# A change to a kernel

A Trainium2 kernel in Tile. Each change is traced through the code before it is run; then its result is given, and at the end why.

## The inputs

From the reference program:

~~~python
D_MODEL = 2048
BATCH = 1
SEQ = 256
DEPTH = 1
DEC_BATCH = 8
DEC_SEQ = 1
PAST_LEN = 2048
PAGE_SIZE = 128
HEAD_DIM = 128
NSA_HEADS = 8
NSA_KV_HEADS = 2
NSA_GROUP = NSA_HEADS // NSA_KV_HEADS
NSA_WIDTH = NSA_HEADS * HEAD_DIM
NSA_KV_WIDTH = NSA_KV_HEADS * HEAD_DIM
CMP_LEN = 32
CMP_STRIDE = 16
CMP_R = CMP_LEN // CMP_STRIDE
CMP_HIDDEN = 128
SEL_BLOCK = 64
SEL_TOPK = 16
N_LOCAL_SEL = 2
WINDOW = 512
Q_BLOCK = 128
FORCE_SCORE = 1e4
ALIBI_MAX = 8.0
GDN_HEADS = 8
GDN_DK = 128
GDN_DV = 128
GDN_QK_WIDTH = GDN_HEADS * GDN_DK
GDN_V_WIDTH = GDN_HEADS * GDN_DV
GDN_CONV_CH = 2 * GDN_QK_WIDTH + GDN_V_WIDTH
CONV_W = 4
GDN_CHUNK = 64
EPS = 1e-6
SCALE = HEAD_DIM ** -0.5
SPLITS = (NSA_WIDTH, 2 * NSA_KV_WIDTH, 2 * NSA_KV_WIDTH, 2 * NSA_KV_WIDTH, 3 * NSA_HEADS, NSA_WIDTH,
          GDN_CONV_CH, GDN_HEADS, GDN_HEADS, GDN_V_WIDTH, D_MODEL, D_MODEL)
IN_WIDTH = sum(SPLITS)
kernel_name = "nsa_gated_deltanet_parallel_hybrid_step"
~~~

The reference program's inputs, by name, type and shape:

~~~text
x_prompt: float32 [1, 256, 2048]
x_sample: float32 [8, 1, 2048]
cache_cmp_kv: float32 [1, 160, 128, 2, 2, 128]
cache_slc_kv: float32 [1, 160, 128, 2, 2, 128]
state_win_kv: float32 [1, 8, 512, 2, 2, 128]
state_gdn_S: float32 [1, 8, 8, 128, 128]
state_gdn_conv: float32 [1, 8, 3, 3072]
page_table: int32 [8, 16]
norm_w: float32 [1, 2048]
w_in: float32 [1, 2048, 11816]
q_norm_w: float32 [1, 128]
k_norm_cmp_w: float32 [1, 128]
k_norm_slc_w: float32 [1, 128]
k_norm_win_w: float32 [1, 128]
cmp_w1_k: float32 [1, 2, 16, 128, 128]
cmp_b1_k: float32 [1, 128]
cmp_w2_k: float32 [1, 128, 128]
cmp_w1_v: float32 [1, 2, 16, 128, 128]
cmp_b1_v: float32 [1, 128]
cmp_w2_v: float32 [1, 128, 128]
conv_w: float32 [1, 4, 3072]
a_log: float32 [1, 8]
dt_bias: float32 [1, 8]
gdn_norm_w: float32 [1, 128]
w_pa: float32 [1, 1024, 2048]
w_pb: float32 [1, 1024, 2048]
w_o: float32 [1, 2048, 2048]
~~~

## The kernel

This version passes the check below. Parts that the changes do not touch are left out, as marked.

~~~python
import math
import numpy as np
import concourse.bacc as _bacc
import concourse.bass as bass
import concourse.tile as tile
from concourse import mybir
from concourse.bass_utils import run_bass_kernel_spmd
F32 = mybir.dt.float32
F32R = mybir.dt.float32r
I32 = mybir.dt.int32
AF = mybir.ActivationFunctionType
ALU = mybir.AluOpType
AX = mybir.AxisListType
PSUM = bass.MemoryType.PSUM
DRAM = bass.MemoryType.DRAM
TP = 256
NB = 8
TT = TP + NB
KC = 16
NPG = 16
EPS = 1e-6
SCALE = 128 ** -0.5
BIG = 1e30
NCMP = 127
PAST = 2048
ORDER = "kgkkgkgkkkkkgkkkkkgkkkkkkkkkkGzzggzzgggGGgzzzGzggppppppGpppggppppppgpZZZGZGGZZZZGGGGGGGGPPPPPPPPPPPPPPPP"
class Cols:
    def __init__(self):
        self.at, self.n, self.parts = {}, 0, []
    def add(self, name, a):
        a = np.asarray(a, np.float32)
        a = a.reshape(a.shape[0], -1)
        full = np.zeros((128, a.shape[1]), np.float32)
        full[: a.shape[0]] = a
        self.at[name] = (self.n, a.shape[1])
        self.n += a.shape[1]
        self.parts.append(full)
    def array(self):
        return np.ascontiguousarray(np.concatenate(self.parts, axis=1))
def decode_rows():
    p = np.arange(128)
    i, r = (p % 32) // 4, p % 4
    return 2 * (i % 4) + p // 64, (p // 32) % 2, r, i < 4
def shape_constants():
# ... lines 45 to 61 left out
    c.add("slp", np.broadcast_to(np.tile(slope, 2) / SCALE, (128, 16)))
# ... lines 63 to 90 left out
CST = shape_constants()
# ... lines 92 to 94 left out
PRM = {}
def prm_layout():
    n = 0
    for name, w in (("nw", 16), ("qw", 1), ("kcw", 1), ("b1k", 1), ("b1v", 1), ("gnw", 1), ("alog", 1), ("dtb", 1),
                    ("cw", 96), ("w2k", 128), ("w2v", 128), ("ksw", 128), ("kww", 128)):
        PRM[name] = (n, w)
        n += w
    return n
NPRM = prm_layout()
OUTS = {
# ... lines 105 to 116 left out
UNITS = ([("kvc", j, 1024 + 128 * j) for j in range(4)] + [("q", j, 128 * j) for j in range(8)]
# ... lines 118 to 121 left out
WIN_AT = {(k, j): i for i, (k, j, _) in enumerate(UNITS)}
def program(tc, A):
    nc = tc.nc
    V, S, T, G, SP = nc.vector, nc.scalar, nc.tensor, nc.gpsimd, nc.sync
    ctxs = []
    def pool(name, bufs=1, space=None):
        p = tc.tile_pool(name=name, bufs=bufs, space=space) if space is not None else tc.tile_pool(name=name, bufs=bufs)
        ctxs.append(p)
        return p.__enter__()
    NS = 13
    cp = pool("cp")
    st = pool("st")
    s8 = pool("s8", bufs=NS)
    tp = pool("tp")
    ps_acc = pool("ps_acc", bufs=2, space=PSUM)
    ps_s = pool("ps_s", bufs=2, space=PSUM)
    ps_b = pool("ps_b", bufs=2, space=PSUM)
# ... lines 139 to 143 left out
    def slot(name, shape, dt=F32):
        return s8.tile(shape, dt, tag="s8", name=name)
    def psb(name):
        return ps_s.tile([128, 512], F32, tag="ps", name=name)
    def psc(name):
        return ps_b.tile([128, 512], F32, tag="pb", name=name)
    def psl(name):
        return ps_l.tile([128, 512], F32, tag="pl", name=name)
    PGD, PG, PV = psl, psc, psb
    cst = cp.tile([128, CST.n], F32, name="cst")
    prm = cp.tile([128, NPRM], F32, name="prm")
    ptf = cp.tile([1, NB * NPG], I32, name="ptf")
    pt16 = cp.tile([16, NPG], I32, name="pt16")
    SP.dma_start(ptf, A["ptflat"])
    def C(name, parts=128):
        o, n = C0[name]
        return cst[0:parts, o:o + n]
    def P(name):
        o, n = PRM[name]
        return prm[:, o:o + n]
    ident, ones = C("ident"), C("ones")
    def tr(out, in_):
        n = in_.shape[0]
        T.transpose(out, in_, ident[0:n, 0:n])
    def mm(out, lhsT, rhs, start=True, stop=True, **k):
        T.matmul(out, lhsT, rhs, start=start, stop=stop, **k)
    NA = 5
    def rqk(k, shape):
        return {"tag": "a", "bufs": NA} if math.prod(shape[1:]) > 64 else {"tag": k}
    def rsq(dst, src, sc, ep, shape):
        key = "x".join(map(str, shape[1:]))
        x_ = tp.tile(shape, F32, name="rqx", **rqk("rqx" + key, shape))
        i_ = tp.tile(shape, I32, name="rqi", **rqk("rqi" + key, shape))
        a_ = tp.tile(shape, F32, name="rqa", **rqk("rqa" + key, shape))
        V.tensor_scalar(x_, src, sc, ep, ALU.mult, ALU.add)
        V.tensor_scalar(i_, x_.bitcast(I32), 1, None, ALU.logical_shift_right)
        V.tensor_scalar(dst.bitcast(I32), i_, -1.0, 1597463007.0, ALU.mult, ALU.add)
        for _ in range(3):
            V.tensor_mul(a_, dst, dst)
            V.scalar_tensor_tensor(a_, a_, -0.5, x_, ALU.mult, ALU.mult)
            V.scalar_tensor_tensor(dst, a_, 1.5, dst, ALU.add, ALU.mult)
    xh = st.tile([128, KC, TT], F32R, name="xh", tag="xh")
    xl = st.tile([128, KC, TT], F32R, name="xl", tag="xl")
    hb = cp.tile([128, 2], F32, name="hb")
    rkc = cp.tile([128, 16], F32, name="rkc")
    kcTp = cp.tile([128, 2, 15], F32, name="kcTp")
    vcp = cp.tile([15, 2, 128], F32, name="vcp")
    ssq = cp.tile([128, 2, 8], F32, name="ssq")
    rqs = cp.tile([128, 2, 8], F32, name="rqs")
    srq = cp.tile([128, 2, 8], F32, name="srq")
    qd = cp.tile([128, 2, NB, 4], F32, name="qd")
    knT = cp.tile([128, 2, 2, NB], F32, name="knT")
    sm = cp.tile([128, TT], F32, name="sm")
    smt = cp.tile([128, 2, 72], F32, name="smt")
    gd = cp.tile([128, 64], F32, name="gd")
    grow = cp.tile([128, 2], F32, name="grow")
    acc2 = cp.tile([128, 128], F32, name="acc2")
    cd = cp.tile([128, 24, 3, NB], F32, name="cd")
    cpo = cp.tile([128, 24, 3], F32, name="cpo")
    qss = cp.tile([128, 2, 8], F32, name="qss")
    beh = cp.tile([128, 2, 8], F32, name="beh")
    oD = cp.tile([128, 64], F32, name="oD")
    warm = tp.tile([128, 1], F32, name="warm", tag="na")
# ... lines 207 to 209 left out
    def tick():
        for g in list(active):
            if rest[id(g)] > 1:
                rest[id(g)] -= 1
                continue
            try:
                rest[id(g)] = next(g) or 1
            except StopIteration:
                active.remove(g)
    def start(g):
        active.append(g)
        rest[id(g)] = 1
        return g
    L = {}
    done = {}
    def mark(k):
        done[k] = done.get(k, 0) + 1
    def wait(k, n=1):
        while done.get(k, 0) < n:
            yield
    def g_xnorm():
        G.dma_start(prm, A["prm"])
        V.tensor_scalar(hb[:, 0:1], P("b1k"), 0.5, None, ALU.mult)
        V.tensor_scalar(hb[:, 1:2], P("b1v"), 0.5, None, ALU.mult)
        yield 7
        G.dma_start(cst, A["cst"])
        G.dma_start(pt16[0:8, :], A["pt"])
        G.dma_start(pt16[8:16, :], A["pt"])
        yield 30
        xt = [slot("xt", [128, 8, TT]) for _ in range(2)]
        for i in range(2):
            SP.dma_start(xt[i], A["xT"][:, 8 * i:8 * i + 8, :])
        sq = slot("xsq", [128, 8, TT])
        a2 = [tp.tile([128, TT], F32, name="xa", tag="a", bufs=NA) for _ in range(2)]
        for i in range(2):
            S.activation(sq, xt[i], AF.Square)
            V.tensor_reduce(a2[i], sq.rearrange("p k t -> p t k"), AX.X, ALU.add)
        V.tensor_add(a2[0], a2[0], a2[1])
        yield 5
        pt = psb("xss")
        mm(pt[:, 0:TT], ones, a2[0])
        rx = tp.tile([128, TT], F32, name="rx", tag="a", bufs=NA)
        rsq(rx, pt[:, 0:TT], 1.0 / 2048, EPS, [128, TT])
        yield 9
        for i in range(2):
            for k in range(8):
                kk = 8 * i + k
                V.scalar_tensor_tensor(xt[i][:, k, :], xt[i][:, k, :], P("nw")[:, kk:kk + 1], rx, ALU.mult, ALU.mult)
                if k % 2:
                    yield 12
                if k % 4 == 3:
                    S.activation(xh[:, kk - 3:kk + 1, :], xt[i][:, k - 3:k + 1], AF.Copy)
                    V.tensor_sub(xl[:, kk - 3:kk + 1, :], xt[i][:, k - 3:k + 1], xh[:, kk - 3:kk + 1, :])
                    mark("x")
                    yield 6
    def three(ps, wh, wl, h, l, start, stop, n):
        mm(ps[:, 0:n], wh, h, start=start, stop=False)
        mm(ps[:, 0:n], wh, l, start=False, stop=False)
        mm(ps[:, 0:n], wl, h, start=False, stop=stop)
    class W:
        def __init__(self, src, kc0, unit, first, last, cols=128, operand=None, evac=None):
            self.__dict__.update(locals())
        def load(self):
            self.raw = st.tile([128, 8, self.cols], F32, name="raw", tag="raw", bufs=3)
            SP.dma_start(self.raw, self.src)
        def split(self):
            self.hi = st.tile([128, 8, self.cols], F32R, name="hi", tag="hi", bufs=3)
            self.lo = st.tile([128, 8, self.cols], F32R, name="lo", tag="lo", bufs=3)
            S.activation(self.hi, self.raw, AF.Copy)
            V.tensor_sub(self.lo, self.raw, self.hi)
        def mms(self, part):
            u = self.unit
            if self.first and part == 0:
                u["ps"] = ps_acc.tile([128, 512], F32, tag="acc", name="acc")
            if not self.operand:
                while done.get("x", 0) < (self.kc0 + 4 * part) // 4 + 1:
                    tick()
            h, l = self.operand() if self.operand else (xh, xl)
            for k in range(4 * part, 4 * part + 4):
                three(u["ps"][0:self.cols], self.hi[:, k, :], self.lo[:, k, :], h[:, self.kc0 + k, :],
                      l[:, self.kc0 + k, :], self.first and k == 0, self.last and k == 7, TT)
            if self.last and self.evac and part:
                self.evac(u["ps"])
    w1h, w1l = {}, {}
    class W1:
        def __init__(self, kv, q):
            self.kv, self.q = kv, q
        def load(self):
            self.raw = st.tile([128, 8, 128], F32, name="raw", tag="raw", bufs=3)
            SP.dma_start(self.raw, A["w1"][self.kv, self.q])
        def split(self):
            kv, q = self.kv, self.q
            if q % 2 == 0:
                w1h[kv, q // 2] = s8.tile([128, 8, 2, 128], F32R, tag="s8", name="w1h")
                w1l[kv, q // 2] = s8.tile([128, 8, 2, 128], F32R, tag="s8", name="w1l")
            sl = slice(4 * (q % 2), 4 * (q % 2) + 4)
            h = w1h[kv, q // 2][:, sl].rearrange("p s r e -> p (s r) e")
            l = w1l[kv, q // 2][:, sl].rearrange("p s r e -> p (s r) e")
            S.activation(h, self.raw, AF.Copy)
            V.tensor_sub(l, self.raw, h)
        def mms(self, part):
            pass
    rawc = {}
    def load_pages(kv, b, part):
        if b >= NB:
            kv, b = kv + 1, b - NB
        if kv > 1:
            return
        if part % 2 == 0:
            rawc.setdefault((kv, b), []).append(slot("rawc", [128, 8, 16, 8, 2]))
        src = A["ccmp"].rearrange("k (n d) f -> k n d f", d=128)
        for j in range(4 * part, 4 * part + 4):
            e = (SP, G, S)[j % 3] if kv + b == 0 else (SP, G)[j % 2]
            r = e.value_load(ptf[0:1, b * NPG + j:b * NPG + j + 1], min_val=0, max_val=159)
            e.dma_start(rawc[kv, b][j // 8][:, j % 8].rearrange("p s c g -> p (s c g)"),
                        src[kv, bass.ds(r, 1)].rearrange("o d f -> (o d) f"))
    acc_c = {}
    class CQ:
        def __init__(self, kv, b, s0, s1, prompt):
            self.__dict__.update(locals())
        def load(self):
            if self.s0 + self.kv + self.b == 0:
                for part in range(4):
                    load_pages(0, 0, part)
        def split(self):
            kv, b, s0, s1 = self.kv, self.b, self.s0, self.s1
            n = 256 + 32 * self.prompt
            self.hi = st.tile([128, s1 - s0, n], F32R, name="hi", tag="hi", bufs=3)
            self.lo = st.tile([128, s1 - s0, n], F32R, name="lo", tag="lo", bufs=3)
            for ph in range(2):
                src = rawc[kv, b][ph][:, :, s0:s1].rearrange("p n s c g -> p s n (c g)")
                h = self.hi[:, :, 128 * ph:128 * ph + 128].rearrange("p s (n c) -> p s n c", n=8)
                l = self.lo[:, :, 128 * ph:128 * ph + 128].rearrange("p s (n c) -> p s n c", n=8)
                S.activation(h, src, AF.Copy)
                V.tensor_sub(l, src, h)
            if self.prompt:
                h = self.hi[:, :, 256:].rearrange("p s (c g) -> p s g c", g=2)
                l = self.lo[:, :, 256:].rearrange("p s (c g) -> p s g c", g=2)
                for g in range(2):
                    src = L["kvc"][:, 2 * kv + g, 0:TP].rearrange("p (c s) -> p s c", s=16)[:, s0:s1]
                    S.activation(h[:, :, g], src, AF.Copy)
                    V.tensor_sub(l[:, :, g], src, h[:, :, g])
        def mms(self, part):
            kv, b = self.kv, self.b
            mid = (self.s0 + self.s1) // 2
            if self.s0 == 0 and part == 0:
                acc_c[0] = ps_acc.tile([128, 512], F32, tag="acc", name="acc")
            ps = acc_c[0]
            n = 254 + 32 * self.prompt
            for s in range(mid, self.s1) if part else range(self.s0, mid):
                h, l = self.hi[:, s - self.s0], self.lo[:, s - self.s0]
                for r in range(2):
                    a, c = w1h[kv, s // 8][:, s % 8, r, :], w1l[kv, s // 8][:, s % 8, r, :]
                    three(ps, a, c, h[:, 2 * r:2 * r + n], l[:, 2 * r:2 * r + n],
                          s == 0 and r == 0, s == 15 and r == 1, n)
            if self.s1 == 16 and part:
                if self.prompt:
                    start(g_cmp_fin(kv, None, ps[:, 256:286], 30))
                start(g_cmp_fin(kv, b, ps, 254))
    def g_cmp_fin(kv, b, ps, n):
        nn = n // 2
        y = tp.tile([128, 254], F32, name="cy", tag="a", bufs=NA)
        t = tp.tile([128, 254], F32, name="ct", tag="a", bufs=NA)
        hs = tp.tile([128, 254], F32, name="chs", tag="a", bufs=NA)
        S.activation(y[:, :n], ps[:, :n], AF.Identity, bias=P("b1v" if kv else "b1k"))
        S.activation(t[:, :n], ps[:, :n], AF.Tanh, bias=hb[:, kv:kv + 1], scale=0.5)
        V.scalar_tensor_tensor(hs[:, :n], t[:, :n], 1.0, y[:, :n], ALU.add, ALU.mult)
        hg = hs[:, :n].rearrange("p (c g) -> p g c", g=2)
        yield 4
        p2 = psb("cf")
        if kv == 0:
            mm(p2[:, :n], P("w2k"), hs[:, :n])
            kg = p2[:, :n].rearrange("p (c g) -> p g c", g=2)
            sq = tp.tile([128, 2, 127], F32, name="csq", tag="a", bufs=NA)
            if b is None:
                S.activation(kcTp, kg, AF.Copy)
            else:
                S.activation(L["kcT"][:, b], kg, AF.Copy, scale=P("kcw"))
            S.activation(sq[:, :, :nn], kg, AF.Square)
            yield 8
            p3 = psb("cf")
            if b is None:
                for g in range(2):
                    mm(p3[:, 16 * g:16 * g + 15], ones, sq[:, g, :nn])
                rk = tp.tile([128, 2, 15], F32, name="rk15", tag="rk15")
                rsq(rk, p3[:, 0:32].rearrange("p (g c) -> p g c", g=2)[:, :, 0:15], 1.0 / 128, 4 * EPS, [128, 2, 15])
                V.tensor_mul(kcTp, kcTp, rk)
                V.tensor_scalar(kcTp, kcTp, P("kcw"), P("qw"), ALU.mult, ALU.mult)
            else:
                for g in range(2):
                    mm(p3[0:127, g:g + 1], sq[:, g, :], ones[:, 0:1])
                V.tensor_copy(rkc.rearrange("p (g b) -> p g b", g=2)[0:127, :, b], p3[0:127, 0:2])
                if b == NB - 1:
                    rk = tp.tile([128, 16], F32, name="rk2", tag="rk2")
                    rsq(rk[0:127], rkc[0:127], 1.0 / 128, 4 * EPS, [127, 16])
                    V.tensor_scalar(rkc[0:127], rk[0:127], SCALE, None, ALU.mult)
        else:
            for g in range(2):
                mm(p2[0:nn, 128 * g:128 * g + 128], hg[:, g, :], P("w2v"))
            if "vc" not in L:
                L["vc"] = slot("vc", [128, NB, 2, 128])
            dst = vcp if b is None else L["vc"][0:127, b]
            S.activation(dst, p2[0:nn, 0:256].rearrange("p (g d) -> p g d", g=2), AF.Copy, scale=0.5)
        mark("cp" if b is None else "cd")
    def ev_kvc(j):
        def f(ps):
            if j == 0:
                L["kvc"] = slot("kvc", [128, 4, TT])
            S.activation(L["kvc"][:, j, :], ps[:, 0:TT], AF.Copy)
            if j == 3:
                G.dma_start(A["o_kvc"], L["kvc"])
        return f
    def ev_q(j):
        def f(ps):
            if j == 0:
                L["qT"] = slot("qT", [128, 8, TT])
            S.activation(L["qT"][:, j, :], ps[:, 0:TT], AF.Copy)
            start(g_qstat(j))
        return f
    def g_qstat(h):
        yield
        pt = psb("qtr")
        jk = tp.tile([128, 128], F32, name="jk", tag="jk")
# ... lines 433 to 436 left out
        if h == 7:
# ... lines 438 to 445 left out
            sq = tp.tile([128, 8, NB], F32, name="qsq", tag="qsq")
# ... lines 447 to 450 left out
            rd = tp.tile([128, 64], F32, name="qrd", tag="qrd")
# ... lines 452 to 468 left out
    def ev_kv(w, j):
        def f(ps):
            if "vt" not in L:
                kk = slot("kTa", [128, 2112])
                kn = slot("kn", [128, 2048])
                L["vt"] = kk[:, 1054:2078].rearrange("p (w t g d) -> p w t g d", w=2, t=2, g=2)
                L["kn"] = kn[:, 0:1024].rearrange("p (w t g d) -> p w t g d", w=2, t=2, g=2)
                L["kTa"] = [kk[:, 0:542].rearrange("p (g n) -> p g n", g=2), kk[:, 542:1054].rearrange("p (g n) -> p g n", g=2)]
                V.tensor_copy(L["kTa"][0][:, :, 0:15], kcTp)
                L["kvd"] = kn[0:NB, 1024:2048].rearrange("p (w k g d) -> p w k g d", w=2, k=2, g=2)
            raw = tp.tile([128, TT], F32, name="kvraw", tag="a", bufs=NA)
            S.activation(raw, ps[:, 0:TT], AF.Copy)
            start(g_kv(w, j // 2, j % 2, raw))
        return f
    def g_kv(w, kv, g, raw):
        pt = psb("kvtr")
        for t in range(2):
            tr(pt[:, 128 * t:128 * t + 128], raw[:, 128 * t:128 * t + 128])
        tr(pt[0:NB, 256:384], raw[:, TP:TT])
        nat = L["vt" if kv else "kn"][:, w, :, g, :]
        natd = L["kvd"][:, w, kv, g, :]
# ... lines 490 to 493 left out
        else:
            jk = tp.tile([128, 128], F32, name="jk", tag="jk")
            s3 = tp.tile([128, 3], F32, name="s3", tag="s3")
            r3 = tp.tile([128, 3], F32, name="r3", tag="r3")
# ... lines 498 to 523 left out
    def ev_small(ps):
        start(g_small(ps))
    def g_small(ps):
        V.memset(sm, 0.0)
        t1 = tp.tile([128, TT], F32, name="sm1", tag="a", bufs=NA)
        t2 = tp.tile([128, TT], F32, name="sm2", tag="a", bufs=NA)
        na = tp.tile([128, 1], F32, name="na", tag="na")
# ... lines 531 to 536 left out
        S.activation(t1[q], t1[q], AF.Exp, scale=-1.0)
        S.activation(na[q], P("alog")[q], AF.Exp)
        S.activation(t2[q], t1[q], AF.Ln, bias=1.0)
# ... lines 540 to 546 left out
        x = tp.tile([24, 6, NB, 4], F32, name="gx", tag="a", bufs=NA)
# ... lines 548 to 552 left out
        xp = tp.tile([24, 2, 2, 2, 32], F32, name="gxp", tag="a", bufs=NA)
# ... lines 554 to 562 left out
    def diag(ps, dst, g):
        d = dst[:, 32 * g:32 * g + 32].rearrange("p (b r) -> p b r", r=4)
        return [(d[:, 0:7], ps[:, 0:476].rearrange("p (b c) -> p b c", c=68)[:, :, 32 * g:32 * g + 4], slice(0, 7)),
                (d[:, 7:8], ps[:, 476 + 32 * g:480 + 32 * g].unsqueeze(1), slice(7, 8))]
    def g_dec_cmp():
# ... lines 568 to 570 left out
        SCm = tp.tile([128, 64], F32, name="dcs", tag="dcs")
        E = tp.tile([64, 128], F32, name="dce", tag="zz", bufs=2)
        PT = tp.tile([128, 64], F32, name="dcp", tag="dcp")
        m1 = tp.tile([64, 4], F32, name="dcm", tag="dcm")
# ... lines 575 to 593 left out
        PR = tp.tile([128, 16], F32, name="dpr", tag="dpr")
# ... lines 595 to 606 left out
        imp = tp.tile([16, 32], F32, name="imp", tag="imp")
# ... lines 608 to 618 left out
        rank = tp.tile([16, 32], F32, name="rank", tag="rank")
        V.tensor_reduce(rank[:, 0:30], sa[:, 0], AX.X, ALU.add)
        pf = tp.tile([16, 16], F32, name="pf", tag="pf")
        pb = tp.tile([16, 16, 2], F32, name="pb", tag="pb")
# ... lines 623 to 630 left out
        vb = tp.tile([16, 2, 16], F32, name="vbl", tag="vbl")
# ... lines 632 to 641 left out
        vt = tp.tile([16, 2, 16], F32, name="vt", tag="vt")
# ... lines 643 to 648 left out
        fx = tp.tile([120, 16], F32, name="fx", tag="fx")
        idx = cp.tile([120, 16], I32, name="idx")
# ... lines 651 to 654 left out
        sb_ = cp.tile([128, 16], F32, name="sbias")
# ... lines 656 to 660 left out
    def new_token(w):
        yield from wait("q")
        pr = tp.tile([128, 128], F32, name="ntp", tag="a", bufs=NA)
        V.memset(pr, 0.0)
        for c in range(2):
            o = lambda t: t[:, 64 * c:64 * c + 64].rearrange("p (g x) -> p g x", g=2)[:, :, 0:16].rearrange(
                "p g (i r) -> p g i r", r=4)
            V.tensor_tensor(o(pr), o(L["qdp"]), knT[:, w].rearrange("p g (i c) -> p c g i", c=2)[:, c, :, :, None]
# ... lines 669 to 675 left out
        sn = tp.tile([128, 8], F32, name="ntm", tag=f"ntm{w}")
        ve = tp.tile([128, 128], F32, name="ntv", tag=f"ntv{w}")
# ... lines 678 to 686 left out
        S.activation(sc, sc, AF.Exp, bias=sn[:, 2:3], accum_out=sn[:, 3:4])
# ... lines 688 to 697 left out
    def scores(out, sc, bias):
        n = sc.shape[-1] // len(out)
        for k, ps in enumerate(out):
            V.scalar_tensor_tensor(sc[:, n * k:n * k + n], ps[:, 0:n], SCALE, bias[:, n * k:n * k + n], ALU.mult, ALU.add)
    def qk(ps, i, keys):
        for j in range(4):
            x = keys(j // 2, j % 2)
            mm(ps[32 * j:32 * j + 32, 0:x.shape[-1]], L["qm"][:, j, i, :], x, start=i == 0, stop=i == 3)
    def pt_rows(name, sc, nt, np_):
        P_ = slot(name, [128, 8, 128])
        for t0 in range(0, nt, 4):
            pt = psb("ptr")
            for t in range(4):
                tr(pt[0:np_, 128 * t:128 * t + 128], sc[:, np_ * (t0 + t):np_ * (t0 + t) + np_])
            S.activation(P_[0:np_, t0:t0 + 4, :], pt[0:np_, :].rearrange("p (t c) -> p t c", t=4), AF.Copy)
        return P_
    def pv_part(po, P_, np_, b, ts, nt, val):
        o = 128 * (b % 4)
        for t in ts:
            for g in range(2):
                j, c = 2 * g + t % 2, 2 * (b % 2) + g
                mm(po[32 * j:32 * j + 32, o:o + 128], P_[0:np_, t, 32 * c:32 * c + 32], val(g, t), start=t < 2, stop=t >= nt - 2)
    def pv_take(po, w, b):
        if b % 4 == 3:
            S.activation(L["X", w][:, b - 3:b + 1, :], po.rearrange("p (b d) -> p b d", b=4), AF.Copy)
    def g_dec_win():
# ... lines 724 to 726 left out
        ps = ps_l.tile([128, 512], F32, tag="pl", name="wsc")
        yield from wait(("nt", 1))
        kr = {}
        def load_k(bp):
            w = slot("wk", [128, 2, 2, 513])
            for bl in range(2):
                b = 2 * bp + bl
                SP.dma_start(w[:, bl, :, 0:512], A["winK"][b])
                V.tensor_copy(w[:, bl, :, 512], knT[:, 1, :, b])
                G.dma_start(A["o_wk"][b], w[:, bl, :, 1:513])
            kr[bp] = w
        vr = {}
        def load_v(bp):
            w = slot("wv", [128, 2, 4, 256])
            for bl in range(2):
                b = 2 * bp + bl
                SP.dma_start(w[:, bl], A["winV"][b])
                o = A["o_wv"][b]
                G.dma_start(o[0:127, :], w[1:128, bl, 0, :])
                G.dma_start(o[127:511, :].rearrange("(t p) f -> p t f", p=128), w[:, bl, 1:4, :])
            vr[bp] = w
        load_k(0)
        yield 3
        for bp in range(4):
# ... lines 751 to 754 left out
            yield 3
            qk(ps, bp, lambda bl, g: kr[bp][:, bl, g, 0:512])
        bb = slot("wb", [128, 2, 512])
        V.tensor_tensor(bb[:, 0].rearrange("p (n m) -> p n m", m=64), C("wrow")[:, :, None].to_broadcast([128, 8, 64]),
# ... lines 759 to 765 left out
        P_ = pt_rows("wP", sc, 4, 128)
        L["X", 1] = slot("X1", [128, NB, 128])
        for b in range(NB):
            if b % 2 == 0 and b < 6:
                load_v(b // 2 + 1)
            if b % 4 == 0:
                po = PV("pvo")
            if b % 2 == 0:
                yield 2
            pv_part(po, P_, 128, b, range(4), 4, lambda g, t: vr[b // 2][:, b % 2, t, 128 * g:128 * g + 128])
            pv_take(po, 1, b)
        yield 5
        pt = psb("smo")
        o = pt[:, 0:64].rearrange("p (g b r) -> p g b r", g=2, b=NB)
        gx = C("gath").rearrange("p (g b r) -> p g b r", g=2, b=NB)
        mm(pt[:, 0:64], acc2, C("perm"), start=True, stop=False)
        for w in range(2):
            for b in range(NB):
                mm(o[:, :, b, :], L["X", w][:, b, :], gx[:, :, b, :], start=False, stop=w * b == 7)
        V.tensor_add(oD, oD, pt[:, 0:64])
        del L["X", 0], L["X", 1]
        mark("oD")
    def g_dec_slc():
        yield from wait("idx")
        yield from wait(("kv", 0), 4)
        ps = [ps_l.tile([128, 512], F32, tag="pl", name="gsc") for _ in range(2)]
        yield from wait(("nt", 0))
        def gather(name, src, b):
            w = slot(name, [128, 2, 8, 128])
            for g in range(2):
                G.indirect_dma_start(out=w[0:120, g].rearrange("p t d -> p (t d)"), out_offset=None, in_=A[src],
                                     in_offset=bass.IndirectOffsetOnAxis(
                                         ap=L["idx"][:, g * 8 + b:g * 8 + b + 1], axis=0))
            return w
        GP, VP = 1, 1
# ... lines 801 to 804 left out
        for b in range(NB):
# ... lines 806 to 810 left out
            for g in range(2):
                for half in range(2):
                    pt = psb("gtr")
                    for t in range(4):
                        tr(pt[:, 120 * t:120 * t + 120], kr[b][0:120, g, 4 * half + t, :])
                    o = kt[b % 2][:, g, 480 * half:480 * half + 480]
                    if half:
                        V.tensor_copy(o, pt[:, 0:480])
                    else:
# ... lines 820 to 822 left out
            if b % 2:
                yield 2
                for half in range(2):
                    qk(ps[half], b // 2, lambda bl, g: kt[bl][:, g, 480 * half:480 * half + 480])
        bb = slot("sb", [128, 2, 960])
        V.tensor_tensor(bb[:, 0].rearrange("p (t n m) -> p t n m", t=8, n=15),
# ... lines 829 to 836 left out
        P_ = pt_rows("sP", sc, 8, 120)
        L["X", 0] = slot("X0", [128, NB, 128])
        yield 2
        for b in range(NB):
# ... lines 841 to 844 left out
            yield 2
            pv_part(po, P_, 120, b, range(8), 8, lambda g, t: vr[b][0:120, g, t, :])
            pv_take(po, 0, b)
            vr[b] = None
        yield
        mark("slc")
    def g_attn():
# ... lines 852 to 858 left out
        z = tp.tile([128, 2, 8, 15], F32, name="pz", tag="pz")
        m = tp.tile([128, 16], F32, name="pm", tag="pm")
        den = tp.tile([128, 16], F32, name="pd", tag="pd")
        b15 = C("base15").rearrange("p (t n) -> p t n", t=2)
        yield 5
        def cmp_soft(g):
            hs = slice(4 * g, 4 * g + 4)
            zg = z[:, :, hs, :]
            v = lambda a: a.rearrange("p (t h) -> p t h", t=2)[:, :, hs]
            mg, dg = v(m), v(den)
            wide = lambda a: a[:, :, :, None].to_broadcast([128, 2, 4, 15])
            V.tensor_reduce(mg, zg, AX.X, ALU.max)
            V.tensor_scalar(mg, mg, -1e20, None, ALU.max)
# ... lines 872 to 879 left out
        def qk_soft(g, w, r):
# ... lines 881 to 886 left out
            zz = tp.tile([128, 384], F32, name="zz", tag="zz", bufs=2)
            mx = tp.tile([128, 2], F32, name="mx", tag="mx", bufs=2)
            dn = tp.tile([128, 2], F32, name="dn", tag="dn", bufs=2)
# ... lines 890 to 904 left out
            for t, (a, b) in enumerate(tt):
                S.activation(zz[:, a:b], zz[:, a:b], AF.Copy, scale=dn[:, t:t + 1])
            if w == 0 and r == 3:
                cmp_soft(g)
            return zz
        at = {}
        def transp(g, w, r, zz):
            if r == 0:
                at[w] = slot("PTt", [128, 4, 4, 128])
            if r == 3:
                p2 = psc("pct")
                for i in range(4):
                    tr(p2[0:15, 128 * i:128 * i + 128], z[:, w, 4 * g + i, :])
                S.activation(at[w][0:15, 3], p2[0:15, :].rearrange("p (a q) -> p a q", a=4), AF.Copy)
            p2 = psc("pst")
            for i in range(3):
                tr(p2[:, 128 * i:128 * i + 128], zz[:, 128 * i:128 * i + 128])
            S.activation(at[w][:, 0:3, r, :], p2[:, 0:384].rearrange("p (a q) -> p a q", a=3), AF.Copy)
        def pv(g):
            pf = [at[w][:, 0:3].rearrange("p a r q -> p a (r q)") for w in range(2)]
            for t in range(2):
                po = psc("po")
                mm(po, vcp[:, g, :], at[t][0:15, 3].rearrange("p r q -> p (r q)"), start=True, stop=False)
                for w in range(2):
                    mm(po, vt[:, w, 0, g, :], pf[w][:, t], start=False, stop=t == 0 and w == 1)
                    if t == 1:
                        mm(po, vt[:, w, 1, g, :], pf[w][:, 2], start=False, stop=w == 1)
                S.activation(oA[:, 4 * g:4 * g + 4, 128 * t:128 * t + 128], po.rearrange("p (r q) -> p r q", r=4), AF.Copy)
        steps = [(g, w, r) for g in range(2) for r in range(4) for w in range(2)]
        zs = {}
        for i in range(len(steps) + 3):
            if i >= 3 and steps[i - 3][1:] == (1, 3):
                pv(steps[i - 3][0])
            if 2 <= i < len(steps) + 2:
# ... lines 939 to 964 left out
    def g_conv(j):
        k, h = j // 8, j % 8
        r = L["qkv", k]
        a = tp.tile([128, 256], F32, name="ca", tag="cv", bufs=2)
        th = tp.tile([128, 256], F32, name="cth", tag="cv2", bufs=2)
# ... lines 970 to 973 left out
        S.activation(th, a, AF.Tanh, scale=0.5)
# ... lines 975 to 983 left out
        elif k == 0:
            sq = tp.tile([128, 256], F32, name="qsq2", tag="cv2", bufs=2)
# ... lines 986 to 991 left out
            if h == 7:
                t = tp.tile([128, 2, 8], F32, name="qst", tag="qst")
                rsq(t, qss, 1.0, 4 * EPS, [128, 2, 8])
                V.tensor_scalar(qss, t, SCALE, None, ALU.mult)
        elif h % 2:
# ... lines 997 to 1001 left out
            jk = tp.tile([128, 128], F32, name="jk", tag="jk")
            s2 = tp.tile([128, 2, 2], F32, name="cs2", tag="cs2")
            r2 = tp.tile([128, 2, 2], F32, name="cr2", tag="cr2")
# ... lines 1005 to 1018 left out
    def g_gdn():
# ... lines 1020 to 1025 left out
        dec = tp.tile([128, 2, 8], F32, name="dec", tag="dec")
        kds = tp.tile([128, 2, 8], F32, name="kds", tag="kds")
        bed = tp.tile([128, 2, 8], F32, name="bed", tag="bed")
        edl = tp.tile([128, 8, 2], F32, name="edl", tag="edl")
# ... lines 1030 to 1042 left out
        for h in range(9):
            if h < 8:
# ... lines 1045 to 1047 left out
                er = tp.tile([128, 256], F32, name="er", tag="a", bufs=NA)
                S.activation(er, pr[:, 0:256], AF.Exp)
                l1 = tp.tile([128, 2, 128], F32, name="l1", tag="a", bufs=NA)
                l2 = tp.tile([128, 2, 128], F32, name="l2", tag="a", bufs=NA)
# ... lines 1052 to 1076 left out
        ad = dp.tile([8, 16, 16, 16], F32, name="ad")
        td = dp.tile([2, 8, 16, 16, 16], F32, name="td")
# ... lines 1079 to 1081 left out
        U = slot("U", [128, 2, 8, 128])
        prod = slot("prod", [128, 1536])
        TI = prod[:, 1024:1536].rearrange("p (h j) -> p h j", j=32)
# ... lines 1085 to 1107 left out
        quads = [(t, hg) for t in range(2) for hg in range(2)]
        def first(w, t, hg):
            p1 = PG("inv")
            for hh in range(4):
# ... lines 1112 to 1127 left out
        def second(w, t, hg, p1):
            n = 64 if w == 64 else 128
            P1 = tp.tile([128, 256], F32, name="P1", tag="a", bufs=NA)
            S.activation(P1[0:n], p1[0:n, 0:256], AF.Copy)
            if w == 64:
                T1 = tp.tile([128, 256], F32, name="T1", tag="a", bufs=NA)
                S.activation(T1[0:64], p1[0:64, 256:512], AF.Copy)
                inv = lambda pr, h: T1[0:64, 64 * (h % 4):64 * (h % 4) + 64]
            elif w == 32:
                for c in range(2):
# ... lines 1138 to 1140 left out
            if w < 64:
                inv = lambda pr, h: TI[pr, 8 * t + h, :]
            return P1, inv
        def third(w, t, hg, P1, inv):
            p2 = PG("inv")
            nc_ = 64 // w
            for hh in range(4):
                for c in range(nc_):
                    pr = slice(2 * w * c, 2 * w * c + max(w, 32))
                    o = 64 * hh + w * c
                    mm(p2[pr, o:o + w], inv(pr, 4 * hg + hh), P1[pr, o:o + w])
            for c in range(nc_):
                pr = slice(2 * w * c, 2 * w * c + w)
                V.tensor_scalar(U[pr, t, 4 * hg:4 * hg + 4, 2 * w * c + w:2 * w * c + 2 * w],
                                p2[pr, 0:256].rearrange("p (h c j) -> p h c j", h=4, c=nc_)[:, :, c, :], -1.0, None, ALU.mult)
        for w in (16, 32, 64):
            held = None
            for q in range(5):
                if q < 4:
                    p1 = first(w, *quads[q])
                    yield 3
                if held:
# ... lines 1163 to 1169 left out
        for h in range(8):
            kb = tp.tile([128, 2, 128], F32, name="kbe", tag="a", bufs=NA)
# ... lines 1172 to 1186 left out
        for t in range(2):
# ... lines 1188 to 1198 left out
            for hg in range(2):
# ... lines 1200 to 1206 left out
                for hh in range(4):
                    h = 4 * hg + hh
                    if t:
                        mm(po[:, 128 * hh:128 * hh + 128], qTg[:, h, tok], Sg[:, h, :], start=True, stop=False)
                    mm(po[:, 128 * hh:128 * hh + 128], aT[:, t, h, :], vn[:, h, :], start=t == 0, stop=True)
                yield
# ... lines 1213 to 1224 left out
        so = tp.tile([128, 2, 8], F32, name="so", tag="so")
        ro = tp.tile([128, 2, 8], F32, name="ro", tag="ro")
        jk = tp.tile([128, 128], F32, name="jk", tag="jk")
# ... lines 1228 to 1246 left out
    def g_gdn_dec():
        yield from wait("conv", 24)
        states = {}
        def state(b0):
            states[b0] = slot("sst", [128, 2, 8, 128])
            S.dma_start(states[b0], A["stS"][b0 // 2])
# ... lines 1253 to 1256 left out
        cv = tp.tile([128, 24, NB], F32, name="dcv", tag="a", bufs=NA)
        th = tp.tile([128, 24, NB], F32, name="dth", tag="a", bufs=NA)
# ... lines 1259 to 1266 left out
        S.activation(th, cv, AF.Tanh, scale=0.5)
        V.scalar_tensor_tensor(cv, th, 1.0, cv, ALU.add, ALU.mult)
        sq = tp.tile([128, 16, NB], F32, name="dsq", tag="dsq", bufs=2)
        S.activation(sq, cv[:, 0:16], AF.Square)
        x = tp.tile([72, 2, 64], F32, name="dx", tag="dsq", bufs=2)
        V.memset(x, 0.0)
        eg8 = tp.tile([128, NB], F32, name="eg8", tag="eg8")
        S.activation(eg8[32:40], sm[32:40, TP:TT], AF.Exp)
        for i, src in enumerate((eg8[32:40], sm[64:72, TP:TT])):
            a = 32 + 32 * i
            V.tensor_tensor(x[a:a + 8, i].rearrange("p (h b) -> p h b", h=8),
                            C("dm")[a:a + 8].rearrange("p (h b) -> p h b", h=8),
                            src[:, None, :].to_broadcast([8, 8, NB]), ALU.mult)
        yield 5
        pt = PGD("dg")
        mm(pt[:, 0:128], ones, sq.rearrange("p h b -> p (h b)"))
        mm(pt[:, 128:256], ones[0:72, :], x.rearrange("p a c -> p (a c)"))
        r = tp.tile([128, 128], F32, name="dr", tag="dsq", bufs=2)
        rsq(r, pt[:, 0:128], 1.0, 4 * EPS, [128, 128])
        eb = tp.tile([128, 2, 64], F32, name="deb", tag="deb")
        S.activation(eb, pt[:, 128:256].rearrange("p (a c) -> p a c", a=2), AF.Copy)
        f64 = lambda a: a.rearrange("p h b -> p (h b)")
        qk = cv[:, 0:16]
        V.scalar_tensor_tensor(f64(cv[:, 0:8]), f64(cv[:, 0:8]), SCALE, r[:, 0:64], ALU.mult, ALU.mult)
        V.tensor_mul(f64(cv[:, 8:16]), f64(cv[:, 8:16]), r[:, 64:128])
        q, k, v = f64(cv[:, 0:8]), f64(cv[:, 8:16]), f64(cv[:, 16:24])
        wq = tp.tile([128, 80, 2], F32, name="wq", tag="wq")
        V.memset(wq[:, 64:80], 0.0)
        u = tp.tile([128, 64], F32, name="du", tag="dcp")
        kq = tp.tile([128, 64], F32, name="dkq", tag="qsq")
# ... lines 1297 to 1305 left out
        od = tp.tile([128, 64], F32, name="dod", tag="dod")
        vn = tp.tile([128, 64], F32, name="dvn", tag="dvn")
        hb3 = lambda a: a.rearrange("p (h b) -> p h b", h=8)
        yield 2
        for b0 in range(0, NB, 2):
# ... lines 1311 to 1316 left out
            rows = [tp.tile([128, 256], F32, name="swr", tag="a", bufs=NA) for _ in range(2)]
# ... lines 1318 to 1323 left out
            pv = p5.rearrange("p (b h x) -> p x b h", b=2, h=8)
            a3 = lambda t: t.rearrange("p (h b) -> p b h", h=8)[:, b0:b0 + 2]
            V.tensor_sub(a3(vn), a3(u), pv[:, 0])
            V.tensor_mul(a3(od), a3(vn), a3(kq))
# ... lines 1328 to 1344 left out
            if b0 + 4 < NB:
                state(b0 + 4)
        so = tp.tile([128, 64], F32, name="dso", tag="qrd")
        S.activation(so, od, AF.Square)
        yield
        p5 = PGD("dn")
        mm(p5[:, 0:64], ones, so)
        ro = tp.tile([128, 64], F32, name="qrd", tag="qrd")
        rsq(ro, p5[:, 0:64], 1.0 / 128, EPS, [128, 64])
        V.scalar_tensor_tensor(hb3(od), hb3(od), P("gnw"), hb3(ro), ALU.mult, ALU.mult)
        L["od"] = hb3(od)
        mark("odec")
    hl = {}
    def ev_z(w, j):
        def f(ps):
            if j == 0:
                hl["h", w] = s8.tile([128, 8, TT], F32R, tag="s8", name="oh")
                hl["l", w] = s8.tile([128, 8, TT], F32R, tag="s8", name="ol")
            while not done.get("oB" if w else "oA"):
                tick()
            o = L["oB" if w else "oA"]
            t = tp.tile([128, TT], F32, name="zt", tag="a", bufs=NA)
            S.activation(t, ps[:, 0:TT], AF.Tanh, scale=0.5)
            V.scalar_tensor_tensor(t, t, 1.0, ps[:, 0:TT], ALU.add, ALU.mult)
            V.scalar_tensor_tensor(t, t, 0.5, o[:, j, :], ALU.mult, ALU.mult)
            S.activation(hl["h", w][:, j, :], t, AF.Copy)
            V.tensor_sub(hl["l", w][:, j, :], t, hl["h", w][:, j, :])
            if j == 7:
                del L["oB" if w else "oA"]
        return f
    gate = {}
    def ev_gate(w, j):
        def f(ps):
            if j % 8 == 0:
                gate[w, j // 8] = slot("gate", [128, 8, TT])
            S.activation(gate[w, j // 8][:, j % 8, :], ps[:, 0:TT], AF.Tanh, scale=0.5)
        return f
    def ev_y(w, n):
        def f(ps):
            g0 = gate[0, n // 8][:, n % 8, :]
            if w == 0:
                V.scalar_tensor_tensor(g0, g0, 1.0, ps[:, 0:TT], ALU.add, ALU.mult)
                return
            if n == 0:
                L["mh"] = st.tile([128, KC, TT], F32R, name="mh", tag="xh")
                L["ml"] = st.tile([128, KC, TT], F32R, name="ml", tag="xl")
            t = tp.tile([128, TT], F32, name="yt", tag="a", bufs=NA)
            V.scalar_tensor_tensor(t, gate[w, n // 8][:, n % 8, :], 1.0, ps[:, 0:TT], ALU.add, ALU.mult)
            V.tensor_add(t, t, g0)
            S.activation(L["mh"][:, n, :], t, AF.Copy)
            V.tensor_sub(L["ml"][:, n, :], t, L["mh"][:, n, :])
        return f
    def ev_o(n):
        def f(ps):
            if n % 8 == 0:
                L["xr"] = slot("xr", [128, 8, TT])
                SP.dma_start(L["xr"], A["xT"][:, n:n + 8, :])
            x = L["xr"][:, n % 8, :]
            V.scalar_tensor_tensor(x, ps[:, 0:TT], 0.5, x, ALU.mult, ALU.add)
            if n % 4 == 3 and n < 15:
                S.dma_start(A["o_y"][:, n - 3:n + 1, :], L["xr"][:, n % 8 - 3:n % 8 + 1, :])
            elif n > 12:
                k = 3 if n == 14 else 1
                if n > 13:
                    S.dma_start(A["o_y"][:, n - k + 1:n + 1, :], L["xr"][:, n % 8 - k + 1:n % 8 + 1, :])
        return f
    halves = []
    def proj(kind, j, ev):
        u = {}
        i = WIN_AT[kind, j]
        halves.append(W(A["win"][i, 0], 0, u, True, False))
        halves.append(W(A["win"][i, 1], 8, u, False, True, evac=ev))
    def at_end(fn):
        h = halves[-1]
        old = h.mms
        def f(part):
            old(part)
            if part:
                fn()
        h.mms = f
    W1_AT = {(0, 0, 0): [(0, 0)], (0, 0, 1): [(0, 1)], (0, 0, 2): [(0, 2)], (0, 0, 3): [(0, 3)],
             (0, 7, 2): [(1, 0), (1, 1)], (1, 0, 0): [(1, 2), (1, 3)]}
    P0 = ((4,), (5, 6), (7, 8), (9,))
    for kv in range(2):
        for b in range(NB):
            prompt = b == (7, 2)[kv]
            cuts = (0, 3, 6, 8, 11, 14, 16) if prompt else (0, 4, 8, 12, 16)
            for q in range(len(cuts) - 1):
                for w in W1_AT.get((kv, b, q), ()):
                    halves.append(W1(*w))
                halves.append(CQ(kv, b, cuts[q], cuts[q + 1], prompt))
                if q < 4:
                    parts = [4 * b + q + 6] if kv + b else P0[q]
                    at_end(lambda kv=kv, parts=parts: [load_pages(kv, i // 4, i % 4) for i in parts])
            if kv == 0 and b == 5:
                for j in range(4):
                    proj("kvc", j, ev_kvc(j))
    def g_seq(*gens):
        for g in gens:
            yield from g()
    def g_oa():
        yield from wait("attn")
        yield from wait("oD", 2)
        for g in range(2):
            V.tensor_copy(L["oA"][:, 4 * g:4 * g + 4, TP:TT],
                          oD.rearrange("p (g b r) -> p g r b", g=2, r=4)[:, g])
        mark("oA")
    def yhalf(w, n):
        halves.append(W(A["wpab"][n, w], 0, {}, True, True, operand=lambda: (hl["h", w], hl["l", w]), evac=ev_y(w, n)))
    for j in range(8):
        proj("q", j, ev_q(j))
    u = {}
    halves.append(W(A["wsm"][0], 0, u, True, False, cols=72))
    halves.append(W(A["wsm"][1], 8, u, False, True, cols=72, evac=ev_small))
    for w, kind in ((0, "kvs"), (1, "kvw")):
        for j in range(4):
            proj(kind, j, ev_kv(w, j))
            if w == 0 and j == 0:
                at_end(lambda: start(g_seq(g_dec_cmp, g_dec_slc, g_dec_win, g_oa)))
    at_end(lambda: start(g_attn()))
    qkv = iter([*range(8, 16), *range(8), *range(16, 24)])
    at = dict(k=qkv, g=iter(range(16)), G=iter(range(16)), z=iter(range(8)), Z=iter(range(8)), p=iter(range(16)),
              P=iter(range(16)))
    for i, c in enumerate(ORDER):
        j = next(at[c])
        if c == "k":
            proj("qkv", j, ev_qkv(j))
            if j == 23:
                at_end(lambda: start(g_gdn_dec()))
                at_end(lambda: start(g_gdn()))
        elif c in "gG":
            proj("g" + "ab"[c == "G"], j, ev_gate(int(c == "G"), j))
        elif c in "zZ":
            proj("z" + "ab"[c == "Z"], j, ev_z(int(c == "Z"), j))
        else:
            yhalf(int(c == "P"), j)
    for n in range(16):
        u = {}
        for i in range(2):
            halves.append(W(A["wo"][n, i], 8 * i, u, i == 0, i == 1, operand=lambda: (L["mh"], L["ml"]),
                            evac=ev_o(n) if i else None))
    LOAD, SPL = 4, 2
    n = len(halves)
    gx = start(g_xnorm())
    L["kcT"] = slot("kcT", [128, NB, 2, 127])
    for i in range(-LOAD, n):
        if 0 <= i + LOAD < n:
            halves[i + LOAD].load()
        if 0 <= i + SPL < n:
            halves[i + SPL].split()
        for part in range(2):
            if i >= 0:
                halves[i].mms(part)
            if i >= -1:
                tick()
    while active:
        tick()
    for c in reversed(ctxs):
        c.__exit__(None, None, None)
def arrays(x_prompt, x_sample, cache_cmp_kv, cache_slc_kv, state_win_kv, state_gdn_S, state_gdn_conv, page_table,
           norm_w, w_in, q_norm_w, k_norm_cmp_w, k_norm_slc_w, k_norm_win_w, cmp_w1_k, cmp_b1_k, cmp_w2_k,
           cmp_w1_v, cmp_b1_v, cmp_w2_v, conv_w, a_log, dt_bias, gdn_norm_w, w_pa, w_pb, w_o):
    ac = np.ascontiguousarray
    f = lambda a: np.asarray(a)
    m = {}
    x = np.concatenate([f(x_prompt)[0], f(x_sample)[:, 0]], axis=0)
    m["xT"] = ac(x.reshape(TT, KC, 128).transpose(2, 1, 0))
    m["cst"] = C1
    m["tri30"] = TRI30
    pt = f(page_table)
    m["pt"] = ac(pt)
    m["ptflat"] = ac(pt.reshape(1, -1))
    prm = np.zeros((128, NPRM), np.float32)
    def put(name, a):
        o, n = PRM[name]
        prm[:, o:o + n] = a
# ... lines 1521 to 1536 left out
    m["win"] = ac(w[:, cols].reshape(2, 8, 128, len(UNITS), 128).transpose(3, 0, 2, 1, 4))
    ws = np.zeros((2048, 72), np.float32)
    ws[:, 0:24] = w[:, 2560:2584]
    ws[:, 32:40] = w[:, 6680:6688]
    ws[:, 64:72] = w[:, 6688:6696]
    m["wsm"] = ac(ws.reshape(2, 8, 128, 72).transpose(0, 2, 1, 3))
    pab = np.stack([f(w_pa)[0], f(w_pb)[0]])
    m["wpab"] = ac(pab.reshape(2, 8, 128, 16, 128).transpose(3, 0, 2, 1, 4))
# ... lines 1545 to 1558 left out
def build(m):
    nc = _bacc.Bacc("TRN2", target_bir_lowering=False, num_devices=1, dynamic_dma_scratch_size=8192)
    A = {}
    for k, a in m.items():
        A[k] = nc.dram_tensor(k, a.shape, mybir.dt.from_np(a.dtype), kind="ExternalInput").ap()
    for k, s in OUTS.items():
        A[k] = nc.dram_tensor(k, s, F32, kind="ExternalOutput").ap()
    with tile.TileContext(nc, schedule_with_timeline_sim=True) as tc:
        program(tc, A)
    nc.finalize()
    return nc
# ... lines 1570 to 1589 left out
def kernel(**inputs):
    m = arrays(**inputs)
    nc = build(m)
    r = run_bass_kernel_spmd(nc, [m], core_ids=[0])
    return results(r.results[0])
~~~

## The check

Each version is built for the chip and then run in the instruction-level simulator with its race detector on. The run must end, and the outputs must be finite and agree with the reference within bounds. A version can fail by a data race, a semaphore race, a deadlock, NaN or inf, wrong values, a read of memory that it has not written, or a refusal by the build. The simulator fills memory that was never written with NaN and refuses most reads of bytes that still belong to an earlier tile. Tile gives a tile its slot at its first write; tiles of one tag take their slots in the order in which the code first writes them, while other ready work may be reordered; a deadlock over slots is found when the kernel is built. The race detector takes semaphore waits and drains, with what follows from them, as order. Queue order serves between TensorE's matmuls and transposes, except in the row-tile case below; on another engine it does not order a compute instruction's write after an earlier compute instruction's read, whatever the distance. It also counts as data races, when nothing orders them, two engines on one PSUM bank and 32-partition quadrant, reads included; two matmuls from different row tiles of one tiling mode into one bank and quadrant; and two Pool instructions in which different Q7 cores both read or both write the same 16 partitions, the cores being counted from each operand's start partition. A wait on an engine's compute instruction covers its earlier compute instructions. Most reads of SBUF or PSUM bytes last written under another tensor's name are refused, padding included.

## Change 1, to the kernel above

~~~diff
--- before.py
+++ after.py
@@ -297,6 +297,9 @@
         def load(self):
             self.raw = st.tile([128, 8, 128], F32, name="raw", tag="raw", bufs=3)
             SP.dma_start(self.raw, A["w1"][self.kv, self.q])
+            if self.kv + self.q == 0:
+                for part in range(2):
+                    load_pages(0, 0, part)
         def split(self):
             kv, q = self.kv, self.q
             if q % 2 == 0:
@@ -324,13 +327,49 @@
             e.dma_start(rawc[kv, b][j // 8][:, j % 8].rearrange("p s c g -> p (s c g)"),
                         src[kv, bass.ds(r, 1)].rearrange("o d f -> (o d) f"))
     acc_c = {}
+    class CH:
+        def __init__(self, half, s0, s1):
+            self.__dict__.update(locals())
+        def load(self):
+            if self.half == 0 and self.s0 == 0:
+                for part in (2, 3):
+                    load_pages(0, 0, part)
+        def split(self):
+            half, s0, s1 = self.half, self.s0, self.s1
+            n = 128 + 2 * half
+            self.hi = st.tile([128, s1 - s0, n], F32R, name="hi", tag="hi", bufs=3)
+            self.lo = st.tile([128, s1 - s0, n], F32R, name="lo", tag="lo", bufs=3)
+            raw = rawc[0, 0]
+            if half:
+                src = raw[0][:, 7, s0:s1, 7]
+                S.activation(self.hi[:, :, 0:2], src, AF.Copy)
+                V.tensor_sub(self.lo[:, :, 0:2], src, self.hi[:, :, 0:2])
+            src = raw[half][:, :, s0:s1].rearrange("p n s c g -> p s n (c g)")
+            h, l = (a[:, :, n - 128:n].rearrange("p s (n c) -> p s n c", n=8) for a in (self.hi, self.lo))
+            S.activation(h, src, AF.Copy)
+            V.tensor_sub(l, src, h)
+        def mms(self, part):
+            s0, s1 = self.s0, self.s1
+            if self.half + s0 + part == 0:
+                acc_c[0] = ps_acc.tile([128, 512], F32, tag="acc", name="acc")
+            ps = acc_c[0]
+            o, n = (126, 128) if self.half else (0, 126)
+            mid = (s0 + s1) // 2
+            for s in range(mid, s1) if part else range(s0, mid):
+                h, l = self.hi[:, s - s0], self.lo[:, s - s0]
+                for r in range(2):
+                    a, c = w1h[0, s // 8][:, s % 8, r, :], w1l[0, s // 8][:, s % 8, r, :]
+                    hr, lr = h[:, 2 * r:2 * r + n], l[:, 2 * r:2 * r + n]
+                    mm(ps[:, o:o + n], a, hr, start=s == 0 and r == 0, stop=False)
+                    mm(ps[:, o:o + n], a, lr, start=False, stop=False)
+                    mm(ps[:, o:o + n], c, hr, start=False, stop=s == 15 and r == 1)
+            if self.half and s1 == 16 and part:
+                start(g_cmp_fin(0, 0, ps, 254))
     class CQ:
         def __init__(self, kv, b, s0, s1, prompt):
             self.__dict__.update(locals())
         def load(self):
-            if self.s0 + self.kv + self.b == 0:
-                for part in range(4):
-                    load_pages(0, 0, part)
+            pass
         def split(self):
             kv, b, s0, s1 = self.kv, self.b, self.s0, self.s1
             n = 256 + 32 * self.prompt
@@ -1422,11 +1461,14 @@
             if part:
                 fn()
         h.mms = f
-    W1_AT = {(0, 0, 0): [(0, 0)], (0, 0, 1): [(0, 1)], (0, 0, 2): [(0, 2)], (0, 0, 3): [(0, 3)],
-             (0, 7, 2): [(1, 0), (1, 1)], (1, 0, 0): [(1, 2), (1, 3)]}
-    P0 = ((4,), (5, 6), (7, 8), (9,))
+    W1_AT = {(0, 7, 2): [(1, 0), (1, 1)], (1, 0, 0): [(1, 2), (1, 3)]}
+    first = (((0, 0), (0, 1)), (0, 0, 8), (4,)), (((0, 2), (0, 3)), (0, 8, 16), (5, 6)), ((), (1, 0, 6), (7, 8)), \
+        ((), (1, 6, 11), (9,)), ((), (1, 11, 16), ())
+    for ws, unit, parts in first:
+        halves += [W1(*w) for w in ws] + [CH(*unit)]
+        at_end(lambda parts=parts: [load_pages(0, i // 4, i % 4) for i in parts])
     for kv in range(2):
-        for b in range(NB):
+        for b in range(kv == 0, NB):
             prompt = b == (7, 2)[kv]
             cuts = (0, 3, 6, 8, 11, 14, 16) if prompt else (0, 4, 8, 12, 16)
             for q in range(len(cuts) - 1):
@@ -1434,7 +1476,7 @@
                     halves.append(W1(*w))
                 halves.append(CQ(kv, b, cuts[q], cuts[q + 1], prompt))
                 if q < 4:
-                    parts = [4 * b + q + 6] if kv + b else P0[q]
+                    parts = [4 * b + q + 6]
                     at_end(lambda kv=kv, parts=parts: [load_pages(kv, i // 4, i % 4) for i in parts])
             if kv == 0 and b == 5:
                 for j in range(4):
~~~

### Trace

1. The hunks, in order.
   - `W1.load`: at `kv + q == 0` it now calls `load_pages(0, 0, part)` for parts 0 and 1 (tag "s8", first rawc tile).
   - New class `CH(half, s0, s1)`: loads parts 2 and 3, splits into tags "hi"/"lo" with width 128 or 130, and accumulates into one "acc" PSUM bank at columns 0:126 or 126:254. It starts `g_cmp_fin(0, 0, ps, 254)`.
   - `CQ.load` becomes `pass`.
   - `W1_AT` loses its (0,0,*) entries and `P0` goes. A list `first` makes nine halves: W1, W1, CH(0,0,8), W1, W1, CH(0,8,16), CH(1,0,6), CH(1,6,11), CH(1,11,16).
   - The loop becomes `range(kv == 0, NB)`, so kv 0 begins at b = 1 and kv 1 at b = 0; `parts` is always `[4 * b + q + 6]`.

2. Load order. With `LOAD, SPL = 4, 2`, i = -4 runs halves[0].load: raw, then pages 0 to 7 into rawc[0,0][0]. At i = -2 halves[2].load creates rawc[0,0][1] and brings pages 8 to 15. CH(0,0,8) splits at i = 0 and CH(1,0,6) at i = 4, both later in code. Is each page written before its first read? Parts 0 to 3 cover j = 0..15, and the reads use the same tile handles, so the dependency is recorded. `ptf` is written by `SP.dma_start(ptf, A["ptflat"])` ahead of every `value_load`.

3. Parts for b ≥ 1. The `at_end` calls give part 4 at i = 2, 5 and 6 at i = 5, 7 and 8 at i = 6, and 9 at i = 7. CQ(0,1,0,4) is halves[9], split at i = 7 before that trip's mms; it needs parts 4 to 7, all in by i = 6. For b = 2, halves[13] splits at i = 11; parts 8, 9, 10, 11 come at i = 6, 7, 9, 10. For b = 3, halves[17] splits at i = 15; parts 12 to 15 come at 11 to 14. No part is skipped or loaded twice: 4..9 from `first`, 10 onwards from `4 * b + q + 6`.

4. Weights. W1(0,0) and W1(0,1) fill w1h[0,0] and w1l[0,0], s = 0..7, at splits i = -2 and -1; CH(0,0,8) reads exactly `w1h[0, s // 8]` for s = 0..7 at i = 2. W1(0,2) and W1(0,3) split at i = 1 and 2; CH(0,8,16) multiplies at i = 5. The first even q creates each tile, so no key is missing.

5. Column arithmetic. One rawc tile holds 8 pages of 8 blocks and 2 heads, so 128 columns (c g). In the old form window c used blocks c and c+1, giving 254 columns. Half 0: n = 126, h[:, 0:126] and h[:, 2:128], so windows 0..62. Half 1: hi is 130 wide; columns 0:2 come from `raw[0][:, 7, s0:s1, 7]`, block 63; columns 2:130 are blocks 64..127. With n = 128 the slices are 0:128 and 2:130, windows 63..126, written at 126:254. The halves join with no gap or overlap, and every hi/lo column read is written.

6. Middle and edge s. CH(1,6,11): mid = 8, part 0 does s = 6, 7 and part 1 does 8, 9, 10; `h[:, s - s0]` runs 0..4 of 5. CH(1,11,16): mid = 13, indices 0..4. CH(1,0,6): 0..5. Shapes [128, s, 2] match between src and `self.hi[:, :, 0:2]`, and the rearranged [128, s, 8, 16] match on both sides.

7. The PSUM bank. Does the second `start` spoil the first half? Half 0 starts at s = 0, r = 0 and stops at s = 15. Half 1's `start=s == 0 and r == 0` comes later on TensorE, clearing the bits of the 2 KiB bank over all four quadrants. The Trainium skill's page "PSUM — Partial Sum Buffer" says that only bits are cleared and that unwritten bytes keep their data; harm arises when the earlier group still has matmuls to issue. Here half 0's last matmul is in halves[5] and half 1's first in halves[6]. The same page says matmuls complete in program order. Columns 0:126 therefore keep their sums. Half 1's remaining matmuls find bits set only on columns 126:254, which are the ones they add to.

8. Bank ownership. `acc_c[0]` is taken at `half + s0 + part == 0`, so only once; CQ takes the next at `self.s0 == 0 and part == 0` in halves[9]. `g_cmp_fin(0, 0, ps, 254)` reads 0:254, all written, after halves[8] part 1. With two acc buffers, b = 2's tile waits on this reader, whose first activations come in the next tick, before that write.

9. Operand rules. Moving width is 126 or 128 and output ends at column 254, within one bank; offset 126 × 4 = 504 bytes is 4-byte aligned. The new copies are SBUF to SBUF on ScalarE and VectorE, all starting at partition 0, so the two VectorE inputs share a quadrant. The hi tile is at most 8 × 128 × 4 = 4096 bytes (6 × 130 × 4 = 3120), the size W already takes, so the tag does not grow.

10. Tags "raw" and "hi"/"lo", bufs=3. The fourth raw (W1(0,3), i = 0) reuses the first, read at i = -2. The fourth hi (CH(1,6,11), split at i = 5) reuses that of CH(0,0,8), multiplied at i = 2; the fifth, at i = 6, needs CH(0,8,16), done at i = 5; the CQ at i = 7 needs CH(1,0,6), done at i = 6. No slot waits on later code.

11. Tag "s8", 13 slots. rawc[0,0][0] now lives until the split at i = 6, because of block 63. By then live tiles are rawc(0,0) 2, w1 4, rawc(0,1) 2, and rawc(0,2)[0]: 9. `g_xnorm` takes xt and xsq at tick 38 (1 + 7 + 30), in i = 17: w1 4, kcT 1, rawc(0,3) 2, rawc(0,4) 2, plus 3, makes 12. That fits.

12. Tag "a", NA = 5. Nine first halves instead of eight shift the finishers by two ticks: they start at ticks 20, 28, 36, 44. At tick 43 `rsq` wants rx and three scratch tiles; csq of b = 2 (written at 40, read at 48) is live, and a2[0] has its last read just before. Five of five. At 44: rx, csq, y, t, hs, again five. The count holds.

13. Names. `first` in `program` is separate from g_gdn's local function and from W's parameter. `range(True, 8)` yields 1..7. The W1_AT entries left load kv 1 as before.

14. Weighing. No step leaves a fault. The riskiest new access is half 1's `start` matmul in the bank that holds half 0's finished sums; it is closed by half 0's `stop=s == 15 and r == 1` standing earlier in TensorE order, and by bits, not data, being cleared. A pass is forecast, with slot timing the remaining doubt.

Verdict before the run: it passes the check (chance of passing: 88 in 100).

### Result

The version passed the check. It also gave the right result on a Trainium2 chip.

## Why change 1 passed

A near version read memory that it had not written, or went out of bounds:

~~~text
RuntimeError: Attempt to read data for sbuf tensor rawc_541 (id: 54) accessed memory that's partially uninitialized
~~~

From that version to this one:

~~~diff
--- before.py
+++ after.py
@@ -1463,6 +1463,6 @@
         h.mms = f
     W1_AT = {(0, 7, 2): [(1, 0), (1, 1)], (1, 0, 0): [(1, 2), (1, 3)]}
-    first = (((0, 0), (0, 1)), (0, 0, 8), ()), (((0, 2), (0, 3)), (0, 8, 16), (4,)), ((), (1, 0, 6), (5, 6)), \
-        ((), (1, 6, 11), (7, 8)), ((), (1, 11, 16), (9,))
+    first = (((0, 0), (0, 1)), (0, 0, 8), (4,)), (((0, 2), (0, 3)), (0, 8, 16), (5, 6)), ((), (1, 0, 6), (7, 8)), \
+        ((), (1, 6, 11), (9,)), ((), (1, 11, 16), ())
     for ws, unit, parts in first:
         halves += [W1(*w) for w in ws] + [CH(*unit)]
~~~

The likeliest break was page order. `CQ(0, 1, 0, 4)` is `halves[9]`, and `SPL = 2` splits it at i = 7, before that trip's matmuls. The `at_end` loads run after part 1 of the matmuls, so parts 4 to 7 must be issued by i = 6. The passing list puts `(4,)` on `halves[2]`, `(5, 6)` on `halves[5]` and `(7, 8)` on `halves[6]`: i = 2, 5 and 6.

The near list put each group one CH unit later: part 4 at i = 5, 5 and 6 at i = 6, 7 and 8 at i = 7. Its split at i = 7 therefore reads the second rawc tile of b = 1 with part 6 (pages 8 to 11) loaded and part 7 (pages 12 to 15) not yet issued. This is likely the `rawc_541` that the message calls "partially uninitialized"; the message names no page. A load coded after a read cannot be a dependency of that read, so Tile adds no wait for it. The deciding rule, that unwritten bytes may as a rule not be read, comes from the message and the check; the trip counts come from the code.

The shared PSUM bank also holds: half 1's `start` matmul comes after half 0's last one, and the PSUM page says `first_mm` clears bits, not data.

The trace in hindsight. Step 3 decided it: "all in by i = 6" for parts 4 to 7 against a split at i = 7 is the margin the near version lost. The last step ranked the PSUM `start` matmul as riskiest, while the near failure lay in the load schedule, but step 3 had closed that with correct numbers. Recounted: load and split trips, finisher ticks 20, 28, 36 and 44, 12 of 13 "s8" slots at tick 38, and five "a" tiles at ticks 43 and 44 all agree with the code. The pass settles the slot timing doubt for the build, and the chip result, given separately, was right.

To carry over. When a change re-spaces hand-placed prefetches in a software-pipelined Tile loop, compute for each consumer the trip of its first read, here the split two trips ahead of the matmuls, and check that every part's load is issued earlier in code order.
